# A change to a kernel

A Trainium2 kernel in Tile. Each change is traced through the code before it is run; then its result is given, and at the end why.

## The inputs

From the reference program:

~~~python
D_MODEL = 1024
BATCH = 1
SEQ = 256
DEPTH = 1
N_MIXERS = 3
CONF_CONV_WIDTH = 31
POOL_WINDOWS = (2, 4, 8, 16)
POOL_GROUPS = len(POOL_WINDOWS)
POOL_GROUP_DIM = D_MODEL // POOL_GROUPS
SHORT_CONV_WIDTH = 3
FFN_CONV_WIDTH = 3
D_FF = 2816
RMS_EPS = 1e-6
LN_EPS = 1e-5
N_A = (DEPTH + N_MIXERS - 1) // N_MIXERS
N_B = (DEPTH + N_MIXERS - 2) // N_MIXERS
N_C = (DEPTH + N_MIXERS - 3) // N_MIXERS
DEPTH_2 = 2
CHUNK = 64
N_MEM = 256
HEAD_DIM = 64
MIX_WIDTH = (D_MODEL * 3) // 4
N_MIX_HEADS = MIX_WIDTH // HEAD_DIM
MEM_WIDTH = D_MODEL - MIX_WIDTH
N_MEM_HEADS = MEM_WIDTH // HEAD_DIM
DECAY_LORA = 64
AAA_LORA = 64
GATE_LORA = 128
Q_BLOCK = 128
N_MIXERS_2 = 2
N_RWKV = (DEPTH_2 + 1) // 2
N_SB = DEPTH_2 // 2
ALPHA = (2 * DEPTH_2) ** 0.25
BETA = (8 * DEPTH_2) ** -0.25
LNX_EPS = 64e-5
RWKV_SHIFT = 3 * MIX_WIDTH + DECAY_LORA + AAA_LORA + GATE_LORA
RWKV_IN = RWKV_SHIFT + MEM_WIDTH
SB_IN = 3 * MIX_WIDTH + MEM_WIDTH
_drawn_inputs = setup_inputs
def setup_inputs(seed=0):
    out = dict(first_inputs(seed))
    for name, value in second_inputs(seed + 1).items():
        if name != "x":
            out[name + "_2"] = value
    return out
def setup_inputs(seed=0):
    import zlib
    import numpy as np
    out = dict(_drawn_inputs(seed))
    spreads = {}
    factors = {'norm_pre_mix': 3.3,
     'norm_post_mix': 3.123,
     'norm_post_ffn': 3.879,
     'a_pw1_b': 7.69,
     'a_dw_b': 4.049,
     'a_ln_g': 2.985,
     'a_ln_b': 8.0,
     'a_pw2_b': 5.195,
     'f_dw_b': 6.976,
     'rwkv_w_up_2': 8.0,
     'rwkv_k_k_2': 4.919,
     'rwkv_k_a_2': 2.982,
     'rwkv_lnx_g_2': 8.0,
     'rwkv_lnx_b_2': 8.0}
    for name, (base, spread) in spreads.items():
        noise = np.random.default_rng([zlib.crc32(name.encode()), seed]).standard_normal(out[name].shape)
        drawn = base * np.exp(spread * noise) if base else spread * noise
        out[name] = __import__('jax').numpy.asarray(drawn.astype(out[name].dtype))
    for name, factor in factors.items():
        out[name] = (out[name] * factor).astype(out[name].dtype)
    return out
~~~

## The kernel

This version passes the check below. Parts that the changes do not touch are left out, as marked.

~~~python
from contextlib import ExitStack
import numpy as np
import concourse.bass as bass
import concourse.tile as tile
from concourse import mybir
F32 = mybir.dt.float32
F32R = mybir.dt.float32r
AF = mybir.ActivationFunctionType
ALU = mybir.AluOpType
AX = mybir.AxisListType
PSUM = bass.MemoryType.PSUM
P = 128
T = 256
KD = 8
NF = 22
HD = 64
NP = 6
CW = 31
UNIT = 1024
N_PE_CONV = 5
RWKV_ORDER = [18, 19, 20, 21] + [j for g in range(3) for j in (
    6 + 2 * g, 7 + 2 * g, 2 * g, 2 * g + 1)] + list(range(12, 18))
ALPHA = 4.0 ** 0.25
RMS_EPS = 1e-6
LN_EPS = 1e-5
LNX_EPS = 64e-5
EXPM05 = float(np.exp(-0.5))
VECS = [
    ("c", 8), ("mod_b", 48), ("norm_pre_mix", 8), ("norm_post_mix", 8), ("norm_pre_ffn", 8),
    ("norm_post_ffn", 8), ("a_pw1_b", 16), ("a_dw_w", CW * 8), ("a_dw_b", 8), ("a_ln_g", 8),
# ... lines 31 to 40 left out
ALL = ("first", "ffn1", "rwkv", "ffn2", "ffn3", "sb", "ffn4")
# ... lines 42 to 45 left out
CONSTS_SB = [("tri", 128), ("negtri", 128), ("bias", 384)]
# ... lines 47 to 52 left out
NCONST = sum(c for _, c in CONSTS)
def constants():
# ... lines 55 to 72 left out
    c["bias"] = np.concatenate([b, np.zeros((P, P)), b], axis=1)
    c["scanm"] = np.broadcast_to((np.arange(T) % HD != 0)[None, :], (P, T))
    return [np.concatenate([np.asarray(c[n], np.float32).reshape(P, k) for n, k in l], axis=1)
            for l in (CONSTS, CONSTS_SB)]
def lay_out(inp, parts=ALL):
    def fm(a):
        return np.ascontiguousarray(a.T.reshape(KD, P, T).transpose(1, 0, 2).reshape(P, KD * T))
    def out_major(w):
        k, m = w.shape
        return w.reshape(KD, P, m // P, P).transpose(2, 1, 0, 3).reshape(m // P, P, UNIT)
    def k_major(w):
        return w.reshape(-1, P, UNIT)
    def moving(w):
        m = w.shape[1] // 256
        return w.reshape(2, 4, P, m, 256).transpose(3, 0, 2, 1, 4).reshape(2 * m, P, UNIT)
    def tail(w, n=4):
        return w[-n * P:].reshape(n, P, 4, 256).transpose(2, 1, 0, 3).reshape(4, P, UNIT)
    def square(w):
        return np.concatenate([k_major(w)[:4], tail(w)])
    def ffn(g, u, w):
        g, u, dn = out_major(g), out_major(u), k_major(w)
        o = []
        for j in range(NF):
            o += [g[j], u[j]]
            if 0 <= j - 2 < NF - 4:
                o.append(dn[j - 2])
        return np.concatenate([np.stack(o), tail(w)])
    d = {}
    d["x"] = fm(inp["x"][0])
    d["mem"] = fm(inp["mem_2"][0])
    d["vecs"] = np.concatenate(
        [np.ascontiguousarray(inp[n]).reshape(cols, P).T for n, cols in VECS], axis=1)
    d["lora"] = np.concatenate([
        np.concatenate([inp["rwkv_w_up_2"][0], inp["rwkv_a_up_2"][0]], axis=0),
# ... lines 107 to 118 stand in the diff
    kv = inp["w_mem_kv_2"]
    mem = list(out_major(kv[:, :256])) + list(moving(kv[:, 256:]))
    need_mem = "rwkv" in parts or "sb" in parts
    if need_mem:
        seq.append(mem[0])
    for i in range(2):
        for n in (1, 2):
            if f"ffn{2 * i + n}" in parts:
                seq += list(ffn(inp[f"ffn{n}_w_gate_2"][i], inp[f"ffn{n}_w_up_2"][i],
                                inp[f"ffn{n}_w_down_2"][i]))
            if n == 1 and i == 0 and need_mem:
                seq += mem[1:]
            if n == 1 and i == 0 and "rwkv" in parts:
                seq += list(out_major(inp["rwkv_w_in_2"][0])[RWKV_ORDER])
            if n == 1 and i == 1 and "sb" in parts:
# ... lines 134 to 136 left out
                seq += [qk[18], qk[19], qk[0], qk[6]]
                for p in range(3):
                    seq += list(val[2 * p:2 * p + 2])
                    if p < 2:
                        seq += [qk[1 + p], qk[7 + p]]
                seq += [qk[j] for p in range(3, NP) for j in (p, 6 + p)]
            if n == 1 and ("rwkv", "sb")[i] in parts:
                seq += list(square(inp["w_out_2"][i]))
    assert len(seq) % 2 == 0
    d["w"] = np.concatenate(seq, axis=1).reshape(P, -1, 2 * UNIT).transpose(1, 0, 2)
    d["consts"], d["consts_sb"] = constants()
    return {k: np.ascontiguousarray(v) for k, v in d.items()}
class Stream:
    def __init__(self, b, chunks):
        self.b = b
        self.chunks = chunks
        self.n_dma = 0
        self.n_split = 0
        self.n_use = 0
        self.half = []
        self.raw, self.parts = {}, {}
    def load(self, upto):
# ... lines 159 to 165 stand in the diff
        for _ in range(self.n_split, upto):
            assert not self.half
            self.split_hi()
            self.split_lo()
# ... lines 170 to 176 stand in the diff
        hi = b.whi.tile([P, UNIT], F32R, name="whi", tag="whi")
        b.nc.scalar.copy(out=hi, in_=raw)
        self.half.append((raw, hi))
    def split_lo(self):
        if not self.half:
            return
        b = self.b
        raw, hi = self.half.pop(0)
        lo = b.wlo.tile([P, UNIT], F32R, name="wlo", tag="wlo")
        b.nc.vector.tensor_tensor(out=lo, in0=raw, in1=hi.bitcast(F32), op=ALU.subtract)
        self.parts[self.n_split] = (hi, lo)
        self.n_split += 1
        if self.n_split % 2 == 0:
            i = self.n_split // 2 - 1
            self.raw.pop(i)
            self.load(i + 1 + b.RAW)
    def take(self, ahead=True):
        u = self.n_use
# ... lines 195 to 210 stand in the diff
    NT = 4
    WARM = 6
    WARM0 = 12
    def __init__(self, ctx, tc, dr, out, parts):
        self.tc, self.nc, self.dr, self.out = tc, tc.nc, dr, out
        self.parts = parts
        self.npool = 0
        e = ctx.enter_context
        self.const = e(tc.tile_pool(name="const", bufs=1))
        self.wraw = e(tc.tile_pool(name="wraw", bufs=self.RAW))
        self.whi = e(tc.tile_pool(name="whi", bufs=self.LEAD + 2))
        self.wlo = e(tc.tile_pool(name="wlo", bufs=self.LEAD + 2))
        self.act = e(tc.tile_pool(name="act", bufs=1))
        self.ps_gu = e(tc.tile_pool(name="ps_gu", bufs=2, space=PSUM))
        self.xr = self.act.tile([P, KD, T], F32, name="xr")
        self.xh = self.act.tile([P, KD, T], F32R, name="xh")
        self.xl = self.act.tile([P, KD, T], F32R, name="xl")
        self.ys = self.act.tile([P, KD, 2, T], F32, name="ys")
# ... lines 229 to 232 left out
    def vec(self, name, i=0, n=1):
        o = VOFF[name] + i
        return self.vecs[:, o:o + n]
# ... lines 236 to 238 left out
    def pool(self, name, space=None, bufs=1, **kw):
        if space is not None:
            kw["space"] = space
        self.npool += 1
        return self.tc.tile_pool(name=f"{name}{self.npool}", bufs=bufs, reuse_waits="tile", **kw)
# ... lines 244 to 254 left out
    def preload(self, func):
        self.nc.scalar.activation(out=self.dummy, in_=self.one1, func=func)
    def fill_gap(self):
        if self.fillers:
            self.fillers.pop(0)()
        else:
            self.keep_warm(self.WARM0)
    def keep_warm(self, n):
        w = self.stream.parts.get(self.stream.n_use)
# ... lines 264 to 266 left out
        for _ in range(n):
            self.nc.tensor.matmul(ps[:, 0, :], lhsT=w[0][:, 0:P], rhs=w[0][:, 0:T], start=True,
                                  stop=True, skip_group_check=True)
    def pump(self, us):
        while us > 0 and self.bg:
            cost, fn = self.bg.pop(0)
            fn()
            us -= cost
    def mm3(self, out, wh, wl, xh, xl, start, stop):
        mm = self.nc.tensor.matmul
        mm(out, lhsT=wh, rhs=xh, start=start, stop=False, skip_group_check=True)
        mm(out, lhsT=wh, rhs=xl, start=False, stop=False, skip_group_check=True)
        mm(out, lhsT=wl, rhs=xh, start=False, stop=stop, skip_group_check=True)
    def gemm_out(self, ps, xh, xl):
        for _ in self.gemm_out_parts(ps, xh, xl):
            pass
    def gemm_out_parts(self, ps, xh, xl):
        wh, wl = self.stream.take()
        for k in range(KD):
            c = slice(k * P, k * P + P)
            self.mm3(ps, wh[:, c], wl[:, c], xh[:, k, :], xl[:, k, :], k == 0, k == KD - 1)
            if k % 2 and k < KD - 1:
                yield 0.66, 1.1 if k == 1 else 0.0, 0.0
    def gemm_outs(self, banks, xh, xl):
        mm = self.nc.tensor.matmul
        ws = [self.stream.take() for _ in range(2 * len(banks))]
        for k in range(KD):
            c = slice(k * P, k * P + P)
            for q in range(3):
                for i, (wh, wl) in enumerate(ws):
                    mm(banks[i // 2][:, i % 2, :], lhsT=(wh, wl, wh)[q][:, c],
                       rhs=(xh, xh, xl)[q][:, k, :], start=k == 0 and q == 0 and i % 2 == 0,
                       stop=k == KD - 1 and q == 2, skip_group_check=True)
    def gemm_tok(self, ps, xh, xl, u):
        mm = self.nc.tensor.matmul
        wh, wl = self.stream.take()
        for m in range(4):
            k = 4 * u + m
            c = slice(m * T, m * T + T)
            for i in range(2):
                t = slice(i * P, i * P + P)
                mm(ps[:, i, :], lhsT=xh[:, k, t], rhs=wh[:, c], start=k == 0 and i == 0, stop=False,
                   skip_group_check=True)
                mm(ps[:, i, :], lhsT=xh[:, k, t], rhs=wl[:, c], start=False, stop=False,
                   skip_group_check=True)
                mm(ps[:, i, :], lhsT=xl[:, k, t], rhs=wh[:, c], start=False, stop=k == KD - 1,
                   skip_group_check=True)
    def gemm_acc(self, acc, ah, al, first):
        wh, wl = self.stream.take()
        for o in range(KD):
            c = slice(o * P, o * P + P)
            self.mm3(acc[o // 2][:, o % 2, :], wh[:, c], wl[:, c], ah, al, first and o % 2 == 0, False)
    def gemm_tail(self, acc, his, los, st, on_tiles):
        def tile(w, b, o, i):
            c = slice((2 * i + o) * P, (2 * i + o) * P + P)
            self.mm3(acc[b][:, o, :], w[0][:, c], w[1][:, c], his[i], los[i], False,
                     i == self.NT - 1)
        for b in range(2):
            w = self.stream.take(False)
            for _ in range(1 + b):
                self.stream.split_hi()
# ... lines 328 to 333 left out
            self.stream.split_lo()
        ws = [self.stream.take(False) for _ in range(2)]
        self.stream.split_hi()
        for k in (4, 6, 5, 7):
# ... lines 338 to 342 left out
            if k == 4:
                self.stream.split_lo()
# ... lines 345 to 350 left out
        self.stream.split_lo()
    def gemm_square(self, st, on_tiles):
        acc = [self.acc_tile(i) for i in range(4)]
        n = KD - self.NT
        for k in range(n):
            self.gemm_acc(acc, self.xh[:, k, :], self.xl[:, k, :], k == 0)
        self.gemm_tail(acc, [self.xh[:, k, :] for k in range(n, KD)],
                       [self.xl[:, k, :] for k in range(n, KD)], st, on_tiles)
    def split_act(self, hi, lo, src):
        self.nc.scalar.copy(out=hi, in_=src)
        self.nc.vector.tensor_tensor(out=lo, in0=src, in1=hi.bitcast(F32), op=ALU.subtract)
    def setup(self):
        nc = self.nc
        c = self.const
        self.vecs = c.tile([P, NV], F32, name="vecs")
        nc.sync.dma_start(out=self.xr.rearrange("p k t -> p (k t)"), in_=self.dr["x"])
        nc.scalar.dma_start(out=self.vecs, in_=self.dr["vecs"])
        if "first" in self.parts:
            self.cact = self.act.tile([P, UNIT], F32, name="cact")
            nc.scalar.dma_start(out=self.cact, in_=self.dr["c"].to_broadcast([P, UNIT]))
        self.inv = c.tile([P, 1], F32, name="inv")
        nc.vector.memset(self.inv, 1.0 / 1024)
# ... lines 373 to 378 stand in the diff
            nc.vector.memset(self.epst[e], e)
        if self.need_mem:
            self.memk = c.tile([P, 2, T], F32, name="memk")
            self.memv = c.tile([P, 2, T], F32, name="memv")
        self.cst = c.tile([P, NCONST], F32, name="cst")
        nc.scalar.dma_start(out=self.cst, in_=self.dr["consts"])
    def apply_tiles(self):
        return ((0, 1), (1, 2), (2, 4), (4, 6), (6, 8))
    def ln_out(self, bc, g, b):
        nc = self.nc
        groups = self.apply_tiles()
        def norm(i, q):
            if i < len(groups):
                k0, k1 = groups[i]
                y = self.ys[:, k0:k1, 0, :]
                nc.vector.tensor_tensor(out=y, in0=y, in1=bc[:, q:q + 1, :].to_broadcast([P, k1 - k0, T]),
                                        op=ALU.add if q else ALU.mult)
        norm(0, 0)
        for i, (k0, k1) in enumerate(groups):
            norm(i, 1)
            for k in range(k0, k1):
                if not self.last:
                    nc.scalar.activation(out=self.xh[:, k, :], in_=self.ys[:, k, 0, :],
                                         func=AF.Identity, scale=g[:, k:k + 1], bias=b[:, k:k + 1])
                nc.vector.tensor_scalar(out=self.xr[:, k, :], in0=self.ys[:, k, 0, :],
# ... lines 404 to 409 left out
            else:
                nc.vector.tensor_tensor(out=self.xl[:, k0:k1, :], in0=self.xr[:, k0:k1, :],
                                        in1=self.xh[:, k0:k1, :].bitcast(F32), op=ALU.subtract)
    def rms_scale(self, bc, src, pairs=None):
        nc = self.nc
        for k0, k1 in pairs or self.apply_tiles():
            nc.vector.tensor_tensor(out=self.ys[:, k0:k1, 0, :], in0=src[:, k0:k1, :],
                                    in1=bc[:, 0:1, :].to_broadcast([P, k1 - k0, T]), op=ALU.mult)
            yield k0, k1
    def modulate(self, k0, k1, g, sh):
        for k in range(k0, k1):
            y = self.ys[:, k, 0, :]
            self.nc.vector.tensor_scalar(out=y, in0=y, scalar1=g[:, k:k + 1], scalar2=sh[:, k:k + 1],
                                         op0=ALU.mult, op1=ALU.add)
        self.split_act(self.xh[:, k0:k1, :], self.xl[:, k0:k1, :], self.ys[:, k0:k1, 0, :])
    def mod_mult(self, raw):
        r = raw.rearrange("p (a k) -> p a k", a=2)
        self.nc.vector.tensor_tensor(out=r, in0=r, in1=self.cact.unsqueeze(1).to_broadcast([P, 2, UNIT]),
                                     op=ALU.mult)
    def mod_sum(self, raw, tiles):
        for h, j in enumerate(tiles):
            r = raw[:, h * UNIT:(h + 1) * UNIT]
            self.nc.scalar.activation(out=r, in_=r, func=AF.Copy, accum_out=self.mod[:, j:j + 1])
# ... lines 433 to 448 stand in the diff
        if not self.need_mem:
            return
        nc = self.nc
        self.memp = ExitStack()
        mp = self.memp.enter_context(self.pool("memp", side="right"))
        self.mh = mp.tile([P, KD, T], F32R, name="mh")
        self.ml = mp.tile([P, KD, T], F32R, name="ml")
        with self.pool("mem") as lp:
            m = lp.tile([P, KD, T], F32, name="m")
            nc.sync.dma_start(out=m.rearrange("p k t -> p (k t)"), in_=self.dr["mem"])
# ... lines 459 to 481 left out
    def ffn(self, conv, st, on_tiles):
        self.mark("ffn")
        with self.pool("ffn") as self.fp:
            first = [self.acc_tile(2), self.acc_tile(3)]
            self.gemm_outs(first, self.xh, self.xl)
            hs = [self.ffn_gate(gu, j, conv) for j, gu in enumerate(first)]
            acc = None
            for j in range(2, NF):
                gu = self.gu_tile()
                for o in range(2):
                    self.gemm_out(gu[:, o, :], self.xh, self.xl)
                if acc is None:
                    acc = [self.acc_tile(i) for i in range(4)]
                if j - 2 < NF - self.NT:
                    self.gemm_acc(acc, *hs.pop(0), j == 2)
                hs.append(self.ffn_gate(gu, j, conv))
                self.pump(2.0)
            self.preload(AF.Sqrt)
            self.mark("ffn tail")
            self.gemm_tail(acc, [h[0] for h in hs], [h[1] for h in hs], st, on_tiles)
    def ffn_gate(self, gu, j, conv):
        nc = self.nc
        h = self.fp.tile([P, T], F32, name="h", tag="h", bufs=2)
        hh = self.fp.tile([P, T], F32R, name="hh", tag="hh", bufs=self.NT + 1)
        hl = self.fp.tile([P, T], F32R, name="hl", tag="hl", bufs=self.NT + 1)
        sg = self.fp.tile([P, T], F32, name="sg", tag="sg", bufs=2)
        if conv:
            u = self.fp.tile([P, 2, T], F32, name="u", tag="u", bufs=2)
            for s in range(2):
                f = j + s * NF
                nc.scalar.activation(out=u[:, s, :], in_=gu[:, s, :], func=AF.Identity,
                                     scale=self.vec("f_dw_w", 2 * 2 * NF + f),
                                     bias=self.vec("f_dw_b", f))
                for tap, sh in ((1, 1), (0, 2)):
                    nc.vector.scalar_tensor_tensor(
                        out=u[:, s, sh:], in0=gu[:, s, :T - sh],
                        scalar=self.vec("f_dw_w", tap * 2 * NF + f), in1=u[:, s, sh:], op0=ALU.mult,
                        op1=ALU.add)
            nc.scalar.activation(out=sg, in_=u[:, 0, :], func=AF.Silu)
            nc.vector.tensor_tensor(out=h, in0=u[:, 1, :], in1=sg, op=ALU.mult)
        else:
            nc.scalar.activation(out=sg, in_=gu[:, 0, :], func=AF.Silu)
            nc.vector.tensor_tensor(out=h, in0=gu[:, 1, :], in1=sg, op=ALU.mult)
        self.split_act(hh, hl, h)
        return hh, hl
# ... lines 527 to 602 stand in the diff
        ul = cp.tile([P, max(npe, 1), CW - 1 + T], F32R, name="ul")
        nc.vector.memset(uh[:, :, :CW - 1].bitcast(F32), 0.0)
        nc.vector.memset(ul[:, :, :CW - 1].bitcast(F32), 0.0)
        def conv_dve(j, i):
            y = self.ys[:, j, 0, :]
            def first():
                nc.vector.tensor_scalar(out=y, in0=upad[:, i, 0:T], scalar1=self.vec("a_dw_w", j),
                                        scalar2=self.vec("a_dw_b", j), op0=ALU.mult, op1=ALU.add)
            def tap(t):
                nc.vector.scalar_tensor_tensor(out=y, in0=upad[:, i, t:t + T],
                                               scalar=self.vec("a_dw_w", t * 8 + j), in1=y,
                                               op0=ALU.mult, op1=ALU.add)
            self.bg.append((0.2, first))
            for t in range(1, CW):
                self.bg.append((0.33, lambda t=t: tap(t)))
            self.bg.append((0.0, lambda: st.add(j, j + 1)))
        for j in order:
            gu = banks[j]
            sg = cp.tile([P, T], F32, name="sg", bufs=2)
            nc.scalar.activation(out=sg, in_=gu[:, 1, :], func=AF.Sigmoid,
                                 bias=self.vec("a_pw1_b", 8 + j))
            if j < ndv:
                u = upad[:, j, CW - 1:]
            else:
                u = cp.tile([P, T], F32, name="uf", bufs=2)
            nc.vector.scalar_tensor_tensor(out=u, in0=gu[:, 0, :], scalar=self.vec("a_pw1_b", j),
                                           in1=sg, op0=ALU.add, op1=ALU.mult)
            if j < ndv:
                conv_dve(j, j)
            else:
                self.split_act(uh[:, j - ndv, CW - 1:], ul[:, j - ndv, CW - 1:], u)
        self.mod_later(8, 20)
        self.mark("conv")
# ... lines 636 to 649 stand in the diff
        while len(self.bg) > 12:
            self.pump(0.1)
        self.preload(AF.Sqrt)
        bc = st.finish(LN_EPS, AF.Silu)
        for k0, k1 in self.apply_tiles():
            n = k1 - k0
            y = self.ys[:, k0:k1, 0, :]
            for q, op in ((0, ALU.mult), (1, ALU.add)):
                nc.vector.tensor_tensor(out=y, in0=y, in1=bc[:, q:q + 1, :].to_broadcast([P, n, T]),
                                        op=op)
            for k in range(k0, k1):
                nc.scalar.activation(out=self.ys[:, k, 0, :], in_=self.ys[:, k, 0, :], func=AF.Silu,
                                     scale=self.vec("a_ln_g", k), bias=self.vec("a_ln_b", k))
            self.split_act(self.xh[:, k0:k1, :], self.xl[:, k0:k1, :], y)
        self.mark("pw2")
        st = Norm(self, False)
        def on_tiles(k0, k1, ps):
            for k in range(k0, k1):
                nc.scalar.activation(out=self.ys[:, k, 0, :], in_=ps[:, k - k0, :], func=AF.Identity,
                                     bias=self.vec("a_pw2_b", k))
            self.pump(2.0)
        self.preload(AF.Sqrt)
        self.gemm_square(st, on_tiles)
        self.pump(1000)
        self.mod_bias(16, 24)
        gg = self.const.tile([P, KD], F32, name="ggm")
        nc.vector.tensor_tensor(out=gg, in0=self.mod[:, 16:24], in1=self.vec("norm_post_mix", 0, 8),
                                op=ALU.mult)
        g1 = self.const.tile([P, KD], F32, name="g1f")
        nc.vector.scalar_tensor_tensor(out=g1, in0=self.mod[:, 32:40], scalar=1.0,
                                       in1=self.vec("norm_pre_ffn", 0, 8), op0=ALU.add, op1=ALU.mult)
        self.mark("rms post")
        bc = st.finish(RMS_EPS, None)
        st = Norm(self, False)
        for k0, k1 in self.rms_scale(bc, self.ys[:, :, 0, :]):
# ... lines 685 to 687 left out
        bc = st.finish(RMS_EPS, AF.Silu)
        for k0, k1 in self.rms_scale(bc, self.xr):
            self.modulate(k0, k1, g1, self.mod[:, 24:32])
    def rms_add(self, k0, k1, gg):
        for k in range(k0, k1):
            self.nc.vector.scalar_tensor_tensor(out=self.xr[:, k, :], in0=self.ys[:, k, 0, :],
                                                scalar=gg[:, k:k + 1], in1=self.xr[:, k, :],
                                                op0=ALU.mult, op1=ALU.add)
    def conv_ffn(self):
        nc = self.nc
        self.mod_later(20, 24)
        st = Norm(self, False)
        def on_tiles(k0, k1, ps):
            nc.scalar.copy(out=self.ys[:, k0:k1, 0, :], in_=ps)
        self.ffn(True, st, on_tiles)
        self.pump(1000)
        self.mod_bias(40, 8)
        gg = self.const.tile([P, KD], F32, name="ggf")
        nc.vector.tensor_tensor(out=gg, in0=self.mod[:, 40:48], in1=self.vec("norm_post_ffn", 0, 8),
                                op=ALU.mult)
        self.mark("ffn norm")
        bc = st.finish(RMS_EPS, AF.Silu)
        for k0, k1 in self.rms_scale(bc, self.ys[:, :, 0, :]):
            self.rms_add(k0, k1, gg)
            self.split_act(self.xh[:, k0:k1, :], self.xl[:, k0:k1, :], self.xr[:, k0:k1, :])
    def residual(self, scale):
        def on_tiles(k0, k1, ps):
            self.nc.vector.scalar_tensor_tensor(out=self.ys[:, k0:k1, 0, :], in0=self.xr[:, k0:k1, :],
                                                scalar=scale, in1=ps, op0=ALU.mult, op1=ALU.add)
        return on_tiles
    def ln_end(self, st, eps, li, func):
        bc = st.finish(eps, func)
        self.ln_out(bc, self.vec("ln_g_2", li * 8, 8), self.vec("ln_b_2", li * 8, 8))
    def swiglu_ln(self, li, func):
        st = Norm(self, True)
        self.ffn(False, st, self.residual(2 * ALPHA))
        self.mark("ffn norm")
        self.last = li == 5
        self.ln_end(st, 4 * LN_EPS, li, func)
    def mixer_ln(self, li):
        st = Norm(self, True)
        self.preload(AF.Sqrt)
        self.mark("wout")
        self.gemm_square(st, self.residual(ALPHA))
        self.mark("mix norm")
# ... lines 733 to 740 stand in the diff
        self.last = False
        self.stream = Stream(self, self.chunks())
# ... lines 743 to 752 stand in the diff
                    self.conv_ffn()
            else:
                self.open_memory()
                for b in range(4):
                    self.split_act(self.xh[:, 2 * b:2 * b + 2, :], self.xl[:, 2 * b:2 * b + 2, :],
                                   self.xr[:, 2 * b:2 * b + 2, :])
            for layer in range(2):
                mix = ("rwkv", "sb")[layer]
                if f"ffn{1 + 2 * layer}" in self.parts:
# ... lines 762 to 764 left out
                if mix in self.parts:
# ... lines 766 to 773 left out
                if f"ffn{2 + 2 * layer}" in self.parts:
                    self.swiglu_ln(3 * layer + 2, AF.Silu)
# ... lines 776 to 778 left out
class Norm:
# ... lines 780 to 784 left out
    def square(self, k0, k1, src=None):
        b = self.b
        y = b.ys[:, k0:k1, 0, :] if src is None else src
        b.nc.scalar.activation(out=b.ys[:, k0:k1, 1, :], in_=y, func=AF.Square)
    def sum(self, k0, k1, eng):
        b, q = self.b, self.q
        for k in range(k0, k1):
            t = b.ys[:, k]
            self.n += 1
            if eng is None or self.n > KD - 2:
                self.rest.append(t)
# ... lines 796 to 799 left out
                if out is None:
                    out = b.tmp.tile([P, 2, T], F32, name="nsum", tag=f"nsum{len(self.sums)}")
                e = b.nc.vector if eng == "dve" else b.nc.gpsimd
                e.tensor_tensor(out=out[:, q:2, :], in0=prev[:, q:2, :], in1=t[:, q:2, :], op=ALU.add)
                self.sums[eng] = (out, out)
    def add(self, k0, k1, src=None, eng="pool"):
        self.square(k0, k1, src)
        self.sum(k0, k1, eng)
    def merge(self):
# ... lines 809 to 815 stand in the diff
        sums = [t for t, _ in self.sums.values()]
        srcs = self.rest[:-1] + sums[-1:] + self.rest[-1:]
        fresh = True
        for i, s in enumerate(srcs):
            for q in range(self.q, 2):
                for h in range(2):
# ... lines 822 to 828 stand in the diff
        if self.mean:
            msq = b.tmp.tile([P, 2], F32, name="msq", tag="msq")
            nc.scalar.activation(out=msq, in_=st[:, 0, :], func=AF.Square)
            for h in range(2):
                m = msq[:, h:h + 1]
                nc.vector.scalar_tensor_tensor(out=sd[:, h:h + 1], in0=st[:, 1, h:h + 1], scalar=m,
                                               in1=m, op0=ALU.max, op1=ALU.subtract)
            nc.scalar.activation(out=sd, in_=sd, func=AF.Sqrt, bias=b.epst[eps])
        else:
            nc.scalar.activation(out=sd, in_=st[:, 1, :], func=AF.Sqrt, bias=b.epst[eps])
        if func is not None:
            b.preload(func)
        nc.vector.reciprocal(out=r[:, 0, :], in_=sd)
        bc = b.ps_st.tile([P, 2, T], F32, name="bc", tag="bc")
        for q in range(2 if self.mean else 1):
            if q:
                nc.vector.scalar_tensor_tensor(out=r[:, 1, :], in0=st[:, 0, :], scalar=-1.0,
                                               in1=r[:, 0, :], op0=ALU.mult, op1=ALU.mult)
            for h in range(2):
                nc.tensor.transpose(bc[:, q, h * P:h * P + P],
                                    in_=r[:, q, h:h + 1].to_broadcast([P, P]), identity=b.k("ident"))
        b.keep_warm(b.WARM)
        return bc
class Mixer:
# ... lines 853 to 860 left out
        while not all(self.free[n] for n in names):
# ... lines 862 to 867 left out
    def add(self, gen, prio=1):
        self.tasks.append([prio, self.now, gen])
        self.tasks.sort(key=lambda t: t[0])
    def idle(self, us):
        n = int(us / 0.11)
        if n:
            w = self.b.stream.parts[self.b.stream.n_use][0]
            pw = self.dump()
            for _ in range(n):
                self.nc.tensor.matmul(pw[:, :T], lhsT=w[:, 0:P], rhs=w[:, 0:T], start=True,
                                      stop=True, skip_group_check=True)
    def weave(self, main):
        self.now = self.dve = 0.0
        self.add(main, 5)
        while self.tasks:
            for t in list(self.tasks):
# ... lines 884 to 901 left out
            else:
                later = [t[1] for t in self.tasks if t[1] > self.now]
                assert later, "tasks wait for each other"
                self.idle(min(later) - self.now)
                self.now = min(later)
    def mem_attention(self, spot):
        nc, b, mp = self.nc, self.b, self.mp
        ident = b.k("ident")
        for tl in range(2):
            yield from self.acquire("norm")
            for h in range(2):
                r = slice(h * HD, h * HD + HD)
                sc = self.ps().rearrange("p (a m) -> p a m", a=2)
                for a in range(2):
                    nc.tensor.matmul(sc[:, a, :], lhsT=self.mq[r, tl, a * P:a * P + P],
                                     rhs=b.memk[r, tl, :], start=a == 0, stop=True,
                                     skip_group_check=True)
                nmx = mp.tile([P, 2], F32, name="nmx", bufs=2)
                nc.vector.tensor_reduce(out=nmx, in_=sc, axis=AX.X, op=ALU.max)
                nc.vector.tensor_scalar(out=nmx, in0=nmx, scalar1=-0.125, scalar2=None, op0=ALU.mult)
                ex = mp.tile([P, 2, T], F32, name="mex", tag="os")
                sm = mp.tile([P, 2], F32, name="msm", bufs=2)
                for a in range(2):
                    nc.scalar.activation(out=ex[:, a, :], in_=sc[:, a, :], func=AF.Exp, scale=0.125,
                                         bias=nmx[:, a:a + 1], accum_out=sm[:, a:a + 1])
# ... lines 927 to 949 left out
        for tl in range(2):
            b.split_act(b.xh[:, 6 + tl, :], b.xl[:, 6 + tl, :], spot[tl])
class Rwkv(Mixer):
# ... lines 953 to 961 left out
    def rsqrt(self, x, n):
        nc, mp = self.nc, self.mp
        I32 = mybir.dt.int32
        y = mp.tile([P, n], F32, name="rsy", bufs=2)
        t = mp.tile([P, n], F32, name="rst", bufs=2)
# ... lines 967 to 970 left out
        for _ in range(3):
# ... lines 972 to 977 left out
    def shifted(self, z, ps, mu, slot):
        nc, b = self.nc, self.b
        m = self.mpad[:, slot, :]
        nc.scalar.activation(out=m[:, 1:], in_=ps, func=AF.Copy, scale=b.vec("rwkv_mu_2", mu))
        nc.vector.scalar_tensor_tensor(out=z, in0=ps, scalar=self.omm[:, mu:mu + 1], in1=m[:, :T],
                                       op0=ALU.mult, op1=ALU.add)
    def work(self, name, shape, bufs=1, tag=None):
        return self.mp.tile([P] + shape, F32, name=name, tag=tag or name, bufs=bufs)
    def project(self):
        nc, b, mp = self.nc, self.b, self.mp
        self.omm = mp.tile([P, 20], F32, name="omm")
        nc.vector.tensor_scalar(out=self.omm, in0=b.vec("rwkv_mu_2", 0, 20), scalar1=-1.0,
                                scalar2=1.0, op0=ALU.mult, op1=ALU.add)
        self.omka = mp.tile([P, NP], F32, name="omka")
        nc.vector.tensor_scalar(out=self.omka, in0=b.vec("rwkv_k_a_2", 0, NP), scalar1=-1.0,
                                scalar2=1.0, op0=ALU.mult, op1=ALU.add)
        ys = b.ys.rearrange("p k a t -> p (k a) t")
# ... lines 995 to 997 left out
        nc.scalar.dma_start(out=lora, in_=b.dr["lora"][:, :768])
        self.lora_g = mp.tile([P, 768], F32, name="lora_g")
        nc.scalar.dma_start(out=self.lora_g, in_=b.dr["lora"][:, 768:])
        self.sgw, self.aa, dwa, self.dg = ys[:, 0:NP], ys[:, NP:2 * NP], ys[:, 12], ys[:, 13]
        self.mq = ys[:, 14:16]
# ... lines 1003 to 1005 left out
        banks = [self.ps().rearrange("p (a t) -> p a t", a=2) for _ in range(2)]
        b.gemm_outs(banks, b.xh, b.xl)
# ... lines 1008 to 1011 left out
        b.preload(AF.Sigmoid)
        nc.scalar.activation(out=self.dg, in_=self.dg, func=AF.Sigmoid)
# ... lines 1014 to 1017 left out
        for g in range(3):
            for name, first in (("zk", 6), ("zr", 0)):
                gu = b.gu_tile()
                z = self.work(name, [2, T], 2)
                yield from b.gemm_out_parts(gu[:, 0, :], b.xh, b.xl)
                yield 0.66, 0.0, 0.0
                yield from b.gemm_out_parts(gu[:, 1, :], b.xh, b.xl)
                for q in range(2):
                    self.shifted(z[:, q, :], gu[:, q, :], first + 2 * g + q, q)
                if first:
# ... lines 1028 to 1031 left out
        for g in range(3):
            gv = b.gu_tile()
            yield from b.gemm_out_parts(gv[:, 0, :], b.xh, b.xl)
            yield 0.66, 0.0, 0.0
            yield from b.gemm_out_parts(gv[:, 1, :], b.xh, b.xl)
# ... lines 1037 to 1042 left out
    def lora(self, lora, dwa):
        nc, b = self.nc, self.b
        yield 0.0, 0.0, 1.5
        for g in range(3):
            for r, dst, bias in ((slice(0, HD), self.sgw, "rwkv_w0_2"),
                                 (slice(HD, P), self.aa, "rwkv_a0_2")):
                for p in (2 * g, 2 * g + 1):
# ... lines 1050 to 1052 left out
                    nc.scalar.activation(out=dst[:, p, :], in_=ps, func=AF.Sigmoid,
                                         bias=b.vec(bias, p))
# ... lines 1055 to 1070 left out
    def prepare(self, g, zk):
# ... lines 1072 to 1078 left out
        for q in range(2):
            nc.scalar.activation(out=sq[:, q, :], in_=zk[:, q, :], func=AF.Square,
                                 scale=b.vec("rwkv_k_k_2", pairs[q]))
# ... lines 1082 to 1086 left out
        nc.gpsimd.tensor_tensor(out=sg, in0=L, in1=sg, op=ALU.subtract)
# ... lines 1088 to 1090 left out
        nc.scalar.activation(out=ar[:, :, 1, :], in_=L3, func=AF.Exp, scale=-EXPM05)
        nc.scalar.activation(out=L, in_=L, func=AF.Exp, scale=EXPM05)
        nc.scalar.activation(out=sg, in_=sg, func=AF.Exp, scale=-EXPM05)
# ... lines 1094 to 1104 left out
        for q in range(2):
            nc.scalar.activation(out=k2[:, q, :], in_=a2[:, q, :], func=AF.Identity,
                                 scale=b.vec("rwkv_k_a_2", pairs[q]),
                                 bias=self.omka[:, pairs[q]:pairs[q] + 1])
# ... lines 1109 to 1112 left out
        zr = self.zr.pop(g)
# ... lines 1114 to 1121 left out
        for q in range(2):
            nc.vector.scalar_tensor_tensor(out=kk[:, q, :], in0=zk[:, q, :],
                                           scalar=b.vec("rwkv_k_k_2", pairs[q]), in1=rnb[:, q, :],
# ... lines 1125 to 1131 left out
        for q in range(2):
            nc.vector.scalar_tensor_tensor(out=rk[:, q, :], in0=zr[:, q, :],
                                           scalar=b.vec("rwkv_r_k_2", pairs[q]), in1=k2[:, q, :],
# ... lines 1135 to 1144 left out
    def group(self, g, ar, kb, pc):
# ... lines 1146 to 1178 left out
        for s in LEVELS:
# ... lines 1180 to 1187 left out
            if s < 32:
# ... lines 1189 to 1194 left out
                tt(out=low(D), in0=low(D), in1=low(dp), op=ALU.subtract)
                nc.vector.transpose(out=Z, in_=D)
                yield 1.4, 0.93, -0.6
            else:
# ... lines 1199 to 1202 left out
                tt(out=Z, in0=Z, in1=dp, op=ALU.subtract)
# ... lines 1204 to 1228 left out
        for q in range(2):
            nc.scalar.activation(out=bon[:, q, :], in_=bon[:, q, :], func=AF.Identity,
                                 bias=b.vec("rwkv_lnx_b_2", pairs[q]))
        op = self.po.tile([P, 2, T], F32, name="op", tag="op")
        for c in range(4):
# ... lines 1234 to 1255 left out
            if c < 3:
                sp = self.ps().rearrange("p (q f) -> p q f", f=HD)[:, :2]
                for q in range(2):
# ... lines 1259 to 1263 left out
                    if c:
                        sd = work("sd", [2, HD], 2)
                        nc.scalar.activation(out=sd, in_=S[:, q], func=AF.Copy, scale=pcc)
# ... lines 1267 to 1322 left out
class StickBreaking(Mixer):
# ... lines 1324 to 1331 left out
    def project(self):
# ... lines 1333 to 1338 left out
        ys = b.ys.rearrange("p k a t -> p (k a) t")
# ... lines 1340 to 1429 left out
    def attend(self, z, e):
        nc = self.nc
        mm = nc.tensor.matmul
        nt = self.sbk["negtri"]
# ... lines 1434 to 1437 left out
        nc.vector.scalar_tensor_tensor(out=e, in0=z, scalar=0.0, in1=self.sbk["bias"], op0=ALU.min,
                                       op1=ALU.add)
# ... lines 1440 to 1455 left out
def build_kernel(tc, dr, out, parts=ALL):
    with ExitStack() as ctx:
        Builder(ctx, tc, dr, out, parts).build()
def kernel(**inputs):
# ... lines 1460 to 1463 left out
    dr = {k: nc.dram_tensor(f"in_{k}", a.shape, mybir.dt.from_np(a.dtype), kind="ExternalInput").ap()
# ... lines 1465 to 1472 left out
~~~

## The check

Each version is built for the chip and then run in the instruction-level simulator with its race detector on. The run must end, and the outputs must be finite and agree with the reference within bounds. A version can fail by a data race, a semaphore race, a deadlock, NaN or inf, wrong values, a read of memory that it has not written, or a refusal by the build. The simulator fills memory that was never written with NaN and refuses most reads of bytes that still belong to an earlier tile. Tile gives a tile its slot at its first write; tiles of one tag take their slots in the order in which the code first writes them, while other ready work may be reordered; a deadlock over slots is found when the kernel is built.

## Change 1, to the kernel above

~~~diff
--- before.py
+++ after.py
@@ -107,12 +107,12 @@
         inp["rwkv_g_up_2"][0]], axis=1)
     d["c"] = inp["c"]
     mod = inp["mod_w"][0].T.reshape(48, P, UNIT)
-    d["mod"] = mod[16:].reshape(16, 2, P, UNIT).transpose(0, 2, 1, 3).reshape(16, P, 2 * UNIT)
+    mod = mod[[j for k in range(KD) for j in (k, KD + k)] + list(range(2 * KD, 48))]
+    d["mod"] = mod.reshape(24, 2, P, UNIT).transpose(0, 2, 1, 3).reshape(24, P, 2 * UNIT)
     seq = []
     if "first" in parts:
         pw1 = inp["a_pw1_w"][0].reshape(KD, P, 2, UNIT)
-        for k in range(KD):
-            seq += [mod[k], mod[KD + k], pw1[k, :, 0], pw1[k, :, 1]]
+        seq += [pw1[k, :, h] for k in range(KD) for h in range(2)]
         seq += list(square(inp["a_pw2_w"][0]))
         fu = inp["f_up_w"][0]
         seq += list(ffn(fu[:, :NF * P], fu[:, NF * P:], inp["f_down_w"][0]))
@@ -159,7 +159,7 @@
         b = self.b
         while self.n_dma < min(upto, len(self.chunks)):
             t = b.wraw.tile([P, 2 * UNIT], F32, name="wraw", tag="wraw")
-            b.nc.sync.dma_start(out=t, in_=self.chunks[self.n_dma][0])
+            b.nc.sync.dma_start(out=t, in_=self.chunks[self.n_dma])
             self.raw[self.n_dma] = t
             self.n_dma += 1
     def split(self, upto):
@@ -170,7 +170,7 @@
     def split_hi(self):
         b = self.b
         i, h = divmod(self.n_split + len(self.half), 2)
-        if i >= len(self.chunks) or not self.chunks[i][1]:
+        if i >= len(self.chunks):
             return
         self.load(i + 1)
         raw = self.raw[i][:, h * UNIT:(h + 1) * UNIT]
@@ -195,16 +195,6 @@
         self.split(u + 1 + (self.b.LEAD if ahead else 0))
         self.n_use += 1
         return self.parts.pop(u)
-    def take_raw(self):
-        i = (self.n_split + len(self.half)) // 2
-        assert not self.chunks[i][1]
-        self.load(i + 1)
-        return self.raw.pop(i)
-    def raw_done(self):
-        assert self.n_split == self.n_use and not self.half
-        self.n_use += 2
-        self.n_split += 2
-        self.load(self.n_use // 2 + self.b.RAW)
 class Builder:
     RAW = 3
     LEAD = 4
@@ -373,6 +363,7 @@
         self.one1 = c.tile([P, 1], F32, name="one1")
         nc.vector.memset(self.one1, 1.0)
         self.dummy = c.tile([P, 1], F32, name="dummy")
+        self.preload(AF.Sqrt)
         self.epst = {}
         for e in (RMS_EPS, LN_EPS, 4 * LN_EPS):
             self.epst[e] = c.tile([P, 1], F32, name=f"eps{len(self.epst)}")
@@ -433,16 +424,18 @@
     def mod_bias(self, first, n):
         m = self.mod[:, first:first + n]
         self.nc.vector.tensor_tensor(out=m, in0=m, in1=self.vec("mod_b", first, n), op=ALU.add)
-    def mod_load(self, i):
-        raw = self.modp.tile([P, 2 * UNIT], F32, name="mraw", tag="mraw")
-        self.nc.sync.dma_start(out=raw, in_=self.dr["mod"][i - 8])
-        return raw
+    def mod_load(self, n):
+        for i in range(self.n_mod, min(self.n_mod + n, 24)):
+            raw = self.modp.tile([P, 2 * UNIT], F32, name="mraw", tag="mraw")
+            self.nc.sync.dma_start(out=raw, in_=self.dr["mod"][i])
+            self.mod_raw.append(raw)
+            self.n_mod += 1
     def mod_later(self, first, last):
         def chunk(i):
-            raw = self.next_mod
+            raw = self.mod_raw.pop(0)
             self.mod_mult(raw)
             self.mod_sum(raw, (2 * i, 2 * i + 1))
-            self.next_mod = self.mod_load(i + 1) if i + 1 < 24 else None
+            self.mod_load(1)
         for i in range(first, last):
             self.bg.append((2.2, lambda i=i: chunk(i)))
     def open_memory(self):
@@ -527,76 +520,78 @@
     def conformer(self, cp):
         nc = self.nc
         self.mod = self.const.tile([P, 48], F32, name="mod")
-        nc.scalar.activation(out=self.cact, in_=self.cact, func=AF.Silu)
         st = Norm(self, False)
         for k in range(KD):
             st.add(k, k + 1, self.xr[:, k:k + 1, :], None)
-        bc = st.finish(RMS_EPS, AF.Sigmoid)
+        bc = st.finish(RMS_EPS, AF.Silu, False)
+        nc.scalar.activation(out=self.cact, in_=self.cact, func=AF.Silu)
+        self.preload(AF.Sigmoid)
         for k in range(KD):
             nc.vector.scalar_tensor_tensor(out=self.ys[:, k, 0, :], in0=self.xr[:, k, :],
                                            scalar=self.vec("norm_pre_mix", k), in1=bc[:, 0, :],
                                            op0=ALU.mult, op1=ALU.mult)
-        nt = 16
+        nt, nparts = 8, 4
         wdh = cp.tile([P, CW * 8], F32R, name="wdh")
         wdl = cp.tile([P, CW * 8], F32R, name="wdl")
         self.split_act(wdh, wdl, self.vec("a_dw_w", 0, CW * 8))
         diags = []
         def diag(i, part):
             j = KD - N_PE_CONV + i
-            t0, t1 = (0, nt) if part == 0 else (nt, CW)
+            t0, t1 = part * nt, min(part * nt + nt, CW)
             d = []
             for nm, w in (("dgh", wdh), ("dgl", wdl)):
-                t = cp.tile([P, nt, P], F32R, name=nm, tag=nm, bufs=2)
+                t = cp.tile([P, nt, P], F32R, name=nm, tag=nm, bufs=3)
                 col = w.rearrange("p (t j) -> p t j", j=8)[:, t0:t1, j:j + 1].bitcast(F32)
                 nc.gpsimd.affine_select(out=t[:, :t1 - t0, :], in_=col.to_broadcast([P, t1 - t0, P]),
                                         pattern=[[0, t1 - t0], [-1, P]], compare_op=ALU.is_equal,
                                         fill=0.0, base=0, channel_multiplier=1)
                 d.append(t)
             return d, t0, t1
-        todo = [(i, part) for i in range(N_PE_CONV) for part in range(2)]
-        for _ in range(2):
+        todo = [(i, part) for i in range(N_PE_CONV) for part in range(nparts)]
+        for _ in range(3):
             if todo:
                 diags.append(diag(*todo.pop(0)))
         self.mark("pw1")
         scb = self.const.tile([P, KD], F32, name="scb")
         nc.vector.tensor_scalar(out=scb, in0=self.vec("mod_b", 8, 8), scalar1=1.0, scalar2=None,
                                 op0=ALU.add)
+        npe, ndv = N_PE_CONV, KD - N_PE_CONV
+        order = [j for i in range(4) for j in (ndv + i, i) if j < KD and (j >= ndv or i < ndv)]
+        order += [j for j in range(KD) if j not in order]
         banks = [self.acc_tile(i) for i in range(4)] + [self.gu_tile(), self.gu_tile()] + [
             self.ps_st.tile([P, 2, T], F32, name=nm, tag=nm) for nm in ("st", "bc")]
         def pw1(k):
             ws = [self.stream.take(False) for _ in range(2)]
             xh, xl = self.xh[:, k, :], self.xl[:, k, :]
-            for j in range(KD):
+            for j in order:
                 c = slice(j * P, j * P + P)
                 for o, (wh, wl) in enumerate(ws):
                     self.mm3(banks[j][:, o, :], wh[:, c], wl[:, c], xh, xl, k == 0 and o == 0,
                              k == KD - 1)
         for k in range(KD + 1):
-            for _ in range(2 if k else 0):
+            if k:
+                self.stream.split_hi()
                 self.stream.split_hi()
             if k < KD:
-                raw = self.stream.take_raw()
+                raw = self.mod_raw.pop(0)
                 self.mod_mult(raw)
+            if k:
+                j = k - 1
+                y, sh, sc = self.ys[:, j, 0, :], self.mod[:, j:k], self.mod[:, KD + j:KD + k]
+                nc.vector.tensor_tensor(out=sh, in0=sh, in1=self.vec("mod_b", j), op=ALU.add)
+                nc.vector.tensor_tensor(out=sc, in0=sc, in1=scb[:, j:k], op=ALU.add)
+                nc.scalar.activation(out=self.xh[:, j, :], in_=y, func=AF.Identity, scale=sc, bias=sh)
+            if k < KD:
                 self.mod_sum(raw, (k, KD + k))
-            for _ in range(2 if k else 0):
+            if k:
                 self.stream.split_lo()
-            if k:
-                pw1(k - 1)
-            if k < KD:
-                self.stream.raw_done()
-                sh, sc = self.mod[:, k:k + 1], self.mod[:, KD + k:KD + k + 1]
-                nc.vector.tensor_tensor(out=sh, in0=sh, in1=self.vec("mod_b", k), op=ALU.add)
-                nc.vector.tensor_tensor(out=sc, in0=sc, in1=scb[:, k:k + 1], op=ALU.add)
-                y = self.ys[:, k, 0, :]
-                nc.scalar.activation(out=self.xh[:, k, :], in_=y, func=AF.Identity, scale=sc, bias=sh)
+                self.stream.split_lo()
                 nc.vector.tensor_scalar(out=y, in0=y, scalar1=sc, scalar2=sh, op0=ALU.mult, op1=ALU.add)
-                nc.vector.tensor_tensor(out=self.xl[:, k, :], in0=y, in1=self.xh[:, k, :].bitcast(F32),
+                nc.vector.tensor_tensor(out=self.xl[:, j, :], in0=y, in1=self.xh[:, j, :].bitcast(F32),
                                         op=ALU.subtract)
-        self.next_mod = self.mod_load(8)
+                pw1(j)
+            self.mod_load(1)
         st = Norm(self, True)
-        npe, ndv = N_PE_CONV, KD - N_PE_CONV
-        order = [j for i in range(4) for j in (ndv + i, i) if j < KD and (j >= ndv or i < ndv)]
-        order += [j for j in range(KD) if j not in order]
         upad = cp.tile([P, max(ndv, 1), CW - 1 + T], F32, name="upad")
         nc.vector.memset(upad[:, :, :CW - 1], 0.0)
         uh = cp.tile([P, max(npe, 1), CW - 1 + T], F32R, name="uh")
@@ -636,14 +631,14 @@
         for i in range(npe):
             j = ndv + i
             cv = self.acc_tile(i % 4)[:, 0, :]
-            for part in range(2):
+            for part in range(nparts):
                 (dh, dl), t0, t1 = diags.pop(0)
                 for t in range(t0, t1):
                     self.mm3(cv, dh[:, t - t0, :], dl[:, t - t0, :], uh[:, i, t:t + T],
                              ul[:, i, t:t + T], t == 0, t == CW - 1)
                 if todo:
                     diags.append(diag(*todo.pop(0)))
-                self.pump(4.8)
+                self.pump(2.4)
             nc.scalar.activation(out=self.ys[:, j, 0, :], in_=cv, func=AF.Identity,
                                  bias=self.vec("a_dw_b", j))
             st.add(j, j + 1)
@@ -733,8 +728,7 @@
         self.ln_end(st, LN_EPS, li, AF.Silu)
     def chunks(self):
         w = self.dr["w"]
-        raw = range(0, 2 * KD, 2) if "first" in self.parts else ()
-        return [(w[i], i not in raw) for i in range(w.shape[0])]
+        return [w[i] for i in range(w.shape[0])]
     def build(self):
         nc = self.nc
         self.need_mem = "rwkv" in self.parts or "sb" in self.parts
@@ -743,10 +737,17 @@
         with self.tc.manual_schedule():
             self.mark("setup")
             self.setup()
-            self.stream.load(self.RAW)
+            self.n_mod, self.mod_raw = 0, []
+            if "first" not in self.parts:
+                self.stream.load(self.RAW)
             self.enter_dense()
             if "first" in self.parts:
-                with self.pool("modp", None, 2) as self.modp:
+                with self.pool("modp", None, 3) as self.modp:
+                    self.mod_load(1)
+                    for i in range(2):
+                        self.mod_load(1)
+                        self.stream.load(i + 1)
+                    self.stream.load(3)
                     with self.pool("conf") as cp:
                         self.conformer(cp)
                     self.open_memory()
@@ -809,7 +810,7 @@
         sums = [t[:, self.q:2, :] for t, _ in self.sums.values()]
         if len(sums) == 2:
             self.b.nc.vector.tensor_tensor(out=sums[1], in0=sums[0], in1=sums[1], op=ALU.add)
-    def finish(self, eps, func):
+    def finish(self, eps, func, ahead=True):
         b, nc = self.b, self.b.nc
         assert self.n == KD
         st = b.ps_st.tile([P, 2, 2], F32, name="st", tag="st")
@@ -822,7 +823,8 @@
                     nc.tensor.matmul(st[:, q, h:h + 1], lhsT=s[:, q, h * P:h * P + P], rhs=b.inv,
                                      start=fresh, stop=i == len(srcs) - 1, skip_group_check=True)
                     fresh = False
-        b.stream.split(b.stream.n_use + b.LEAD)
+        if ahead:
+            b.stream.split(b.stream.n_use + b.LEAD)
         b.fill_gap()
         sd = b.tmp.tile([P, 2], F32, name="sd", tag="sd")
         r = b.tmp.tile([P, 2, 2], F32, name="rn", tag="rn")
~~~

### Trace

**Step 1. The hunks in order.**
- `lay_out`: `d["mod"]` becomes 24 chunks ordered (k, 8+k) for k<8, then 16..47; the `w` stream loses its mod units and starts with 16 `pw1` units.
- `Stream`: chunks lose their flag, and `take_raw` and `raw_done` go.
- `setup`: a `preload(AF.Sqrt)` after `dummy`.
- `mod_load`/`mod_later`: a list `mod_raw` and a counter `n_mod`; tag `mraw`.
- `conformer`: `cact` Silu moved, `diag` in 4 parts with `bufs=3`, `pw1` loop reordered, `mod_load(1)` per trip.
- conv: 20 pumps of 2.4 replace 10 of 4.8.
- `build`: `modp` has 3 buffers; loads interleave mod and stream chunks.
- `finish`: optional `ahead`.

**Step 2. Does the mod layout agree with its columns?** Position 2k holds tile k and 2k+1 holds 8+k, so chunk k matches `self.mod_sum(raw, (k, KD + k))`. From position 16 on the index list is `range(2 * KD, 48)`, so chunk i≥8 holds tiles 2i and 2i+1, matching `(2 * i, 2 * i + 1)`. The first 16 stream units are `pw1[k, :, 0]` and `pw1[k, :, 1]`, which `pw1(k)` takes as a pair. The unit count loses 16 and stays even.

**Step 3. Early reads.** `preload` reads `one1`, which `nc.vector.memset(self.one1, 1.0)` writes two lines earlier. `cact` gets its Silu before the first `mod_mult`. With `finish(..., False)` no unit is split, so `parts.get(self.stream.n_use)` gives None in `keep_warm`. The earlier version also had no split unit there, since its first chunk was flagged raw and `split_hi` returned; the guard itself is left out.

**Step 4. The `pw1` loop by hand.**
- k=0: pop chunk 0, multiply, sum into columns 0 and 8, then `mod_load(1)`.
- k=1: two `split_hi` for units 0 and 1 (stream chunk 0); multiply chunk 1; columns 0 and 8 get their bias; `xh[:, 0]` is written from `y` before `y` is changed in place; chunk 1 is summed; two `split_lo`; `xl[:, 0]`; `pw1(0)` takes units 0 and 1.
- k=8: no pop, `j=7`, columns 7 and 15 were summed in trip 7. `raw` is not touched. Units 14 and 15 are split and taken.

Bank starts: `k == 0 and o == 0` marks the first matmul in each of eight banks whatever the order of j. The values hold.

**Step 5. Diagonals.** Parts are 0–8, 8–16, 16–24 and 24–31. Three are built in advance in 3 buffers; each trip pops one, uses it, then builds the next. `start` is at t=0 and `stop` at t=30. Per partition the tags take 2·3·4 KiB = 24 KiB against 2·2·8 KiB = 32 KiB, while `modp` grows by 8 KiB. The sum with `conf` open is level; later scopes cannot be totalled from the printed lines.

**Step 6. How many `mraw` tiles are outstanding?** `build` loads one, then two more: n_mod=3, in three slots. The loop `for k in range(KD + 1)` ends each trip with an unguarded `self.mod_load(1)`, nine loads, while `if k < KD` pops only eight. Trips 0 to 7 load chunks 3 to 10, each after the last use of the chunk three earlier. Trip 8 loads chunk 11 (n_mod=12), and chunks 8, 9 and 10 are all unused. Four tiles, three slots: the DMA of chunk 11 needs a slot that `chunk(8)` frees later in the code. From here `chunk(i)` loads chunk i+4, which needs the slot of chunk i+1 (23 and 20 share 2 modulo 3).

**Step 7. Does that late release close a cycle during the conv?** The blocked DMA sits on `nc.sync`. When trip 8's second `split_lo` made n_split=16, `self.load(i + 1 + b.RAW)` with i=7 had already issued stream chunks 0 to 10. The conv takes no stream unit, so Vector and Scalar reach `chunk(8)`, and the slot is freed. The same holds from `chunk(8)` through `chunk(18)` as long as they are emitted in the conv. No cycle yet.

**Step 8. When is `chunk(19)` emitted?** `bg` holds three convolutions of 0.2 + 30·0.33 = 10.1, plus a zero-cost item, then 12 chunks of 2.2. A pump of 2.4 takes about eight taps, so about 12 or 13 pumps finish the 96 items. Each later pump takes two chunks, since 0.2 is left after the first. Seven or eight pumps remain, room for 14 to 16 chunks, so all 12 are emitted in the conv or just after. At the latest, `self.pump(1000)` after `gemm_square` empties the list.

**Step 9. What waits behind `chunk(19)`?** It issues the DMA of chunk 23, whose slot is held by 20, 21 or 22. The first of these to be used is chunk 20, in `mod_later(20, 24)` of `conv_ffn`, reached first by `self.pump(2.0)` at the end of trip j=2 of `ffn`.

With `chunk(19)` in the conv, stream chunks 0 to 10 (units 0 to 21) are issued. `finish(LN_EPS, AF.Silu)` splits to n_use+4 = 20, which issues loads of chunks 11 and 12 behind the blocked DMA. In `gemm_square`, the take of unit 18 splits to 18+1+4 = 23, so unit 22, the first half of chunk 11. Its `nc.scalar.copy` waits for that DMA, the DMA stands behind chunk 23's on the sync queue, and chunk 23 waits for `mod_mult` on Vector and `mod_sum` on Scalar of chunk 20, both written much later on the waiting queues. The Trainium skill's PSUM page gives the Scalar and Vector queues as strict FIFO. The cycle is closed.

**Step 10. Does the latest possible emission escape?** With `chunk(19)` at `pump(1000)`, n_use=24. After four `gemm_acc` takes n_split=24, and the printed `split_hi` calls of the tail (1+2+1) carry it to 28, so chunks up to 16 (units to 33) are issued. Before `chunk(20)` the ffn takes units 24 to 30; the take of unit 30 splits to 35 and needs unit 34, chunk 17, issued behind the blocked DMA. It still closes.

**Step 11. Could reordering dissolve it?** Chunk 20 is already resident, and its multiply depends on nothing in the stream, so a scheduler free to lift it, or to pass stream loads over the blocked one, would escape. The body stands under `with self.tc.manual_schedule():`, which suggests the written order is kept; the builder's code for it is not printed.

**Step 12. Weighing.** Values, operands and first writes close. The one finding is the ninth `mod_load(1)`, which keeps the mod queue one tile ahead of its three slots and parks a sync DMA in front of weights that its own release needs. The forecast is a deadlock over slots, found at the build; the remaining doubt is how freely ready work may be moved.

Verdict before the run: it deadlocks (chance of passing: 23 in 100).

### Result

The version deadlocked.

~~~text
DeadlockException: Deadlock detected!
Tile mraw_1503 (needed by I-1504, InstDMACopy from kernel.py::430) is waiting for a slot of tag 'mraw' (without tag= or offset=, a tile's tag is its name) of pool 'modp4' (bufs=3); all of that tag's slots are held by mraw_1433, mraw_1469, mraw_1474.
If the tiles on a line above must be live at the same time, raise bufs= for their tag or give some of them another tag.
  line 1469, in kernel: with tile.TileContext(nc) as tc:
~~~

## Trying a fix

Steps 6 and 9 found this fault. By bg arithmetic, mraw_1503 is chunk 23, loaded by chunk(19) in the eighteenth conv pump; mraw_1433, mraw_1469 and mraw_1474 are chunks 20, 21 and 22. The loop needs one load per pop, so its ninth load must go.

~~~diff
--- before.py
+++ after.py
@@ -591,5 +591,6 @@
                                         op=ALU.subtract)
                 pw1(j)
-            self.mod_load(1)
+            if k < KD:
+                self.mod_load(1)
         st = Norm(self, True)
         upad = cp.tile([P, max(ndv, 1), CW - 1 + T], F32, name="upad")
~~~

Eight pops now meet eight loads, so n_mod leaves the loop at 11 with chunks 8, 9 and 10 resident. Each chunk(i) then loads chunk i+3 into the slot it has just used; chunk(19) loads 22, and chunk(20) loads 23. No tile or byte is added. What remains is a fault that the deadlock hid, such as a value or a race near the new early loads, or in lines left out. Chance of passing: 88 in 100.

The patched version gave wrong values.

~~~text
output 0 (1, 256, 1024): relative error 4.577e-01 (under 2e-2 is asked for); farthest at (0, 130, 292): 1.5817985534667969 for -1.0012117624282837
~~~

### A second try, on top of the first

The run shows that the first fault is gone, and with it the slot deadlock; a second one that it hid now shows as relative error 4.577e-01. `ndv` is 3. In the comprehension for `order`, i=3 offers 6 and 3, and 3 passes through `j >= ndv`, so the list is 3, 0, 4, 1, 5, 2, 6, 3, 7. Before change 1 only the gate loop walked it, and repeating bank 3 there was harmless. The change makes `pw1` walk it too. At k=0 the second visit restarts bank 3, but for k=1 to 7 it adds all products again, so bank 3 sums seven of eight k tiles twice. A repair has to name each j once. Mending `order` keeps the new sequence and serves both loops; going back to `range(KD)` would undo it.

~~~diff
--- before.py
+++ after.py
@@ -557,5 +557,5 @@
                                 op0=ALU.add)
         npe, ndv = N_PE_CONV, KD - N_PE_CONV
-        order = [j for i in range(4) for j in (ndv + i, i) if j < KD and (j >= ndv or i < ndv)]
+        order = [j for i in range(4) for j in (ndv + i, i) if j < KD and (j > i or i < ndv)]
         order += [j for j in range(KD) if j not in order]
         banks = [self.acc_tile(i) for i in range(4)] + [self.gu_tile(), self.gu_tile()] + [
~~~

At i=3 the test keeps 6 and drops 3, so `order` becomes 3, 0, 4, 1, 5, 2, 6, 7, with eight distinct banks. Each bank then gets 48 matmuls over the loop and one start. The gate loop loses only its repeat of j=3, which rewrote equal values, and no tile is added. A further value fault, in later or left-out lines, is the remaining risk; the duplicate alone explains a large error. Chance of passing: 95 in 100.

The patched version passed the check.

The run confirms both repairs: after the guard the build ended and values could be compared, and with the mended `order` they agree. The second hunk was run only on top of the guard, and the patched version was not run on a chip. The patch cures both faults and adds no order. It gives up only the ninth early load and the gate loop's repeat of tile 3.

## Why change 1 failed

The rule that decides the deadlock is in the message: a tile without a free slot waits for a release. Such a wait is a deadlock only where the release comes to depend on the waiting load or on what is queued behind it. Before the change the loop loaded no tile from `modp`. One load followed it, and each `chunk(i)` loaded only chunk i+1, with two buffers in the pool.

The second fault has another rule. A matmul without the start flag adds where the `has_written` bit is set and overwrites where it is clear, as the Trainium skill's page "PSUM — Partial Sum Buffer" states, so a bank visited twice for one k with no start between counts those products twice. The old `pw1` walked `range(KD)`, which names each bank once. The start flag protects only k = 0. The simulator raised no error for it; the comparison with the reference showed it.

On a chip. The build stops while the instructions are being ordered, so no program exists and nothing reaches a chip.

The trace in hindsight. Step 4 is false where it says that the bank starts mark the first matmul in each of eight banks whatever the order of j, and that the values hold; step 12 repeats this with "Values, operands and first writes close" and "The one finding". It never expanded the list that `pw1` now walks, in which 3 stands twice, so that bank 3 gets two starts at k = 0. The build stopped before any values could be compared, so the first run could not show this.

Step 6 decided the deadlock, and steps 8 and 9 carry it to chunk 23 and to stream chunk 11 behind it. An exact count of step 8 puts `chunk(8)` in pump 12 and `chunk(19)` alone in pump 18, inside its ranges.

The result settles step 11's doubt: reordering did not dissolve the cycle. That step leaned on `manual_schedule`, whose code is not printed. Step 10 rested partly on left-out tail lines, and its late emission is not the case that occurs.

To carry over. When a prefetch moves into a loop with one extra trip, count loads against pops through the last trip and compare the unused tiles with `bufs`. If one is over, follow the load still waiting at the end of a phase and see what shares its DMA queue. When a list built for one loop is given to another, write it out: a repeat that only rewrites values in the first can add them twice in the second.
